# A change to a kernel

A Trainium2 kernel in Tile. Each change is traced through the code before it is run; then its result is given, and at the end why.

## The inputs

From the reference program:

~~~python
D_MODEL = 1024
BATCH = 1
SEQ = 256
DEPTH = 1
HEAD_DIM = 128
MOBA_HEADS = 6
MOBA_BLOCK = 256
MOBA_TOPK = 3
MOBA_QCHUNK = 32
GMLP_GROUPS = 6
GMLP_GROUP_DIM = 128
GMLP_CHUNK = 128
XATTN_HEADS = 4
MEM_LEN = 256
ROPE_THETA = 500000.0
ROT_DIM = HEAD_DIM // 4
EPS = 1e-6
A_WIDTH = MOBA_HEADS * HEAD_DIM
B_WIDTH = GMLP_GROUPS * GMLP_GROUP_DIM
C_WIDTH = XATTN_HEADS * HEAD_DIM
IN_SPLITS = (A_WIDTH, A_WIDTH, A_WIDTH, A_WIDTH, B_WIDTH, B_WIDTH, B_WIDTH, C_WIDTH, C_WIDTH, D_MODEL, D_MODEL, D_MODEL)
IN_WIDTH = 4 * A_WIDTH + 3 * B_WIDTH + 2 * C_WIDTH + 3 * D_MODEL
kernel_name = "hybrid_moba_gmlp_xattn_gated_layer"
_drawn_inputs = setup_inputs
def setup_inputs(seed: int = 0) -> dict:
    key = jax.random.key(seed)
    ks = jax.random.split(key, 16)
    f32 = jnp.float32
    def nrm(k, shape, fan_in):
        return jax.random.normal(k, shape, f32) * (fan_in ** -0.5)
    def gain(k, shape):
        return 1.0 + 0.1 * jax.random.normal(k, shape, f32)
    return {
        "x": jax.random.normal(ks[0], (BATCH, SEQ, D_MODEL), f32),
        "mem": jax.random.normal(ks[1], (BATCH, MEM_LEN, D_MODEL), f32),
        "norm_g": gain(ks[2], (DEPTH, D_MODEL)),
        "mem_norm_g": gain(ks[3], (DEPTH, D_MODEL)),
        "final_norm_g": gain(ks[4], (D_MODEL,)),
        "w_in": nrm(ks[5], (DEPTH, D_MODEL, IN_WIDTH), D_MODEL),
        "w_mem_kv": nrm(ks[6], (DEPTH, D_MODEL, 2 * C_WIDTH), D_MODEL),
        "gmlp_ln_g": gain(ks[7], (DEPTH, B_WIDTH)),
        "w_spatial": nrm(ks[8], (DEPTH, GMLP_GROUPS, GMLP_CHUNK, GMLP_CHUNK), GMLP_CHUNK),
        "b_spatial": gain(ks[9], (DEPTH, GMLP_GROUPS, GMLP_CHUNK)),
        "w_branch_a": nrm(ks[10], (DEPTH, A_WIDTH, D_MODEL), A_WIDTH),
        "w_branch_b": nrm(ks[11], (DEPTH, B_WIDTH, D_MODEL), B_WIDTH),
        "w_branch_c": nrm(ks[12], (DEPTH, C_WIDTH, D_MODEL), C_WIDTH),
        "w_out": nrm(ks[13], (DEPTH, D_MODEL, D_MODEL), D_MODEL),
    }
def setup_inputs(seed=0):
    import zlib
    import numpy as np
    out = dict(_drawn_inputs(seed))
    spreads = {}
    factors = {'mem_norm_g': 8.0, 'gmlp_ln_g': 2.676, 'b_spatial': 4.25}
    for name, (base, spread) in spreads.items():
        noise = np.random.default_rng([zlib.crc32(name.encode()), seed]).standard_normal(out[name].shape)
        drawn = base * np.exp(spread * noise) if base else spread * noise
        out[name] = __import__('jax').numpy.asarray(drawn.astype(out[name].dtype))
    for name, factor in factors.items():
        out[name] = (out[name] * factor).astype(out[name].dtype)
    return out
~~~

## The kernel

This version passes the check below. Parts that the changes do not touch are left out, as marked.

~~~python
from contextlib import ExitStack
import numpy as np
import concourse.bass as bass
import concourse.tile as tile
from concourse import mybir
from concourse._compat import with_exitstack
from concourse.masks import make_identity
F32 = mybir.dt.float32
F32R = mybir.dt.float32r
BF16 = mybir.dt.bfloat16
AF = mybir.ActivationFunctionType
OP = mybir.AluOpType
AX = mybir.AxisListType
PSUM = bass.MemoryType.PSUM
D = 1024
S = 256
KD = D // 128
HA, GB, HC = 6, 6, 4
AW, BW, CW = 768, 768, 512
EPS = 1e-6
SCALE = 128 ** -0.5
NEG = -3.0e38
CH = 1024
PIECE = 2 * CH
NG = 2 * KD
LATE, LATER = range(26, 27), 1
PAD = 16
PITCH = PIECE + PAD
SPAN = {"fea": 2.78, "st": 1.365}
AHEAD = 1.2
ORDER = (1, 2, 5, 3, 6, 7, 4)
FAST = 5
SEQUENCE = ("qc0 . qc1 qc2 qc3 . q0 k0 . q1 . . k1 q2 . k2 q3 k3 . . q4 k4 . . q5 k5 . . ga0 ga1 . ga2 ga3 . . "
            "ga4 ga5 . . gc0 . gc1 . gc2 gc3 . ub4 ub5 . . gb4 gb5 . . w00 w01 . . w10 w11 . w02 w12 . . w03 w04 "
            ". . w05 w13 . . w14 w15 . w06 w07 . w16 w17")
def plan():
    p = [("mvk", 0), ("vvb", 0)]
    st = [("st", (g, i)) for g in range(FAST) for i in ORDER]
    for what in SEQUENCE.split():
        if what == ".":
            p.append(st.pop(0))
        elif what[0] == "w":
            p.append(("br", (int(what[1]), int(what[2]))))
        else:
            p.append((what[:-1], int(what[-1])))
    assert not st, len(st)
    return p
TOK = ("vvb",)
HALVES = [("v", 0), ("k", 0), ("k", 1), ("v", 1), ("v", 2), ("k", 2), ("v", 3), ("k", 3), ("v", 4), ("k", 4), ("v", 5),
          ("k", 5), ("k", 6), ("k", 7), ("v", 6), ("v", 7)]
PLAN = plan()
PE, DVE, ACT, POOL, QUEUE = range(5)
RATE = (1.0, .93, .93, 1.0, 1.0)
class Units:
    def __init__(self, start, ahead, margin):
        self.t, self.ahead, self.margin = [start] * 5, ahead, margin
        self.todo, self.end, self.pe, self.room = [], {}, {}, 0.0
    def add(self, name, e, us, fn, after=(), first=False, wait=0.0, due=10 ** 6):
        self.todo.insert(0 if first else len(self.todo), (name, e, us, fn, tuple(after), wait, due))
    def chain(self, name, *parts, after=(), due=10 ** 6, first=False):
        for i, (e, us, fn) in enumerate(parts):
            n = name if i == len(parts) - 1 else f"{name}.{i}"
            self.add(n, e, us, fn, after, due=due[i] if isinstance(due, list) else due, first=first)
            after = [n]
    def run(self, e, us, ready=0.0):
        self.t[e] = max(self.t[e], ready) + us * RATE[e]
        if e == POOL:
            self.t[DVE] += 0.4 * us
        return self.t[e]
    def ready(self, after):
        return max([self.end[a] for a in after], default=0.0) + 0.1
    def fits(self, u, i, pe, now):
        name, e, us, fn, after, wait, due = u
# ... lines 74 to 84 left out
    def slot(self, i, pe):
        now, u = self.t[PE], True
        while u:
# ... lines 88 to 90 left out
            if u:
# ... lines 92 to 98 left out
                at = self.ready(after)
                self.end[name] = (at if e is None else self.run(e, us, at)) + wait
                fn()
@with_exitstack
def tile_hybrid_layer(ctx: ExitStack, tc: tile.TileContext, mw, xT, mem, x, fin_g, ln_g, w, ws, w_sp, b_sp, b_spt, rope, out):
    nc = tc.nc
    ctx.enter_context(tc.manual_schedule())
    const = ctx.enter_context(tc.tile_pool(name="const", bufs=1))
    act = ctx.enter_context(tc.tile_pool(name="act", bufs=1))
    wts = ctx.enter_context(tc.tile_pool(name="wts", bufs=1))
    work = ctx.enter_context(tc.tile_pool(name="work", bufs=2))
    psum = ctx.enter_context(tc.tile_pool(name="psum", bufs=1, space=PSUM))
    V = {}
    def slot_tile(name, shape, tag, dt=F32):
        V[name] = act.tile(shape, dt, name=name, tag=tag)
        return V[name]
    def pair(name, tag, n):
        t = slot_tile(name, [128, n, 2, S], tag, F32R)
        V[name + "h"], V[name + "l"] = t[:, :, 0, :], t[:, :, 1, :]
        return V[name + "h"], V[name + "l"]
    def bank():
        return psum.tile([128, 512], F32, name="aux", tag="aux", bufs=4)
    def acc_bank():
        return psum.tile([128, 512], F32, name="acc", tag="acc", bufs=4)
    def tsl(t):
        return slice(t * 128, (t + 1) * 128)
    def hsl(h):
        return slice(h * 128, (h + 1) * 128)
    LOPAD = 64
    RAW, SPL, LEAD, JT = 3, 5, 4, 2
    raw, hi, lo = {}, {}, {}
# ... lines 130 to 146 left out
    PLAIN = [c for c, k in enumerate(chunks) if k[0] != "st"]
    place = {c: divmod(m, 2) for m, c in enumerate(PLAIN)}
    def raw_alloc(j):
        raw[j] = wts.tile([128, PIECE], F32, name="raw", tag="raw", bufs=RAW)
    def load_part(j, a, b):
        src = bass.AP(tensor=w.tensor, offset=w.offset + (j - 4) * 128 * PITCH + a, ap=[[PITCH, 128], [1, b - a]])
        nc.sync.dma_start(raw[j][:, a:b], src)
    def load(j):
        raw_alloc(j)
        parts = 2 if 13 <= j < 22 else 1
        for i in range(parts):
            load_part(j, i * PIECE // parts, (i + 1) * PIECE // parts)
    def block(g, i, h):
        return bass.AP(tensor=ws.tensor, offset=ws.offset + (4 * g + i) * 128 * PITCH + h * CH, ap=[[PITCH, 128], [1, CH]])
    def form_tile(i):
        if f"form{i}" not in V:
            V[f"form{i}"] = (wts if i == 0 else act).tile([128, PIECE], F32, name=f"form{i}", tag=("f0", "mr")[i])
        return V[f"form{i}"]
    def form_half(i, h):
        return form_tile(i)[:, h * CH:(h + 1) * CH]
    def form_load(i, g, b, h):
        nc.sync.dma_start(form_half(i, h), block(g, b, h))
    def form_add(i, g, b, h):
        nc.gpsimd.dma_start(form_half(i, h), block(g, b, h), accum_op=OP.add)
    def form_sum(i, g, b, h):
        nc.vector.tensor_tensor(form_half(i, h), form_half(i, h), form_half(1 - i, h), OP.add)
        U.run(DVE, 1.23)
    FORMS = {1: (0, 0), 5: (0, 1), 6: (0, 3), 4: (0, 2), 2: (1, 2), 7: (1, 1), 3: (1, 3)}
    def buf(g, i):
        return FORMS[i][0] ^ (g % 2)
    HOW = {5: (form_add, 8.0), 7: (form_add, 8.0), 4: (form_add, 8.0), 6: (form_sum, 1.5)}
    def split_alloc(c):
        if "hi" not in V:
            for n, pad in (("hi", 0), ("lo", LOPAD)):
                if pad:
                    wts.tile([128, pad], F32, name=n + "pad", tag=n + "pad")
                V[n] = wts.tile([128, SPL, CH], F32R, name=n, tag=n)
        hi[c], lo[c] = V["hi"][:, c % SPL, :], V["lo"][:, c % SPL, :]
    def source(c):
        if c in place:
            q, h = place[c]
            return raw[q][:, h * CH:(h + 1) * CH]
        _, g, i, h = chunks[c]
        return form_half(buf(g, i), h)
    def split_hi(c, a=0, b=CH):
        nc.scalar.activation(hi[c][:, a:b], source(c)[:, a:b], AF.Copy)
    def split_lo(c, a=0, b=CH):
        nc.vector.tensor_tensor(lo[c][:, a:b], source(c)[:, a:b], hi[c][:, a:b].bitcast(F32),
                                OP.subtract)
    def split(c):
        split_alloc(c)
        split_hi(c)
        split_lo(c)
    def split2(src, dh, dl):
        nc.scalar.activation(dh, src, AF.Copy)
        nc.vector.tensor_tensor(dl, src, dh.bitcast(F32), OP.subtract)
    XW = S + 512
    st = [act.tile([128, NG + 4 * XW], F32, name="st0", tag="p1"), act.tile([128, 4 * XW], F32, name="st1", tag="p2")]
    gain = st[0][:, 0:NG]
    gains = const.tile([128, NG], F32, name="gains")
    def st_k(k, a, b):
        o = (NG if k < 4 else 0) + (k % 4) * XW
        return st[k // 4][:, o + a:o + b]
    def slice_k(k, a, b):
        row = NG + XW + 512
        return bass.AP(tensor=mw.tensor, offset=mw.offset + 128 * row * k + a, ap=[[row, 128], [1, b - a]])
    def load_st(queue, k, a, b):
        o = 0 if k < 4 else -NG - 4 * XW
        a, b = (a and a + NG, b + NG) if k == 0 else (a, b)
        src = slice_k(k, a, b)
        o += NG + k * XW if k else 0
        queue.dma_start(st[k // 4][:, o + a:o + b], src)
    def mem_k(k):
        return st_k(k, 0, S)
    def load_wk(queue, k, n=1, a=0, b=512):
        row = NG + XW + 512
        o = (XW if k else NG + XW) + a
        src = bass.AP(tensor=mw.tensor, offset=mw.offset + 128 * row * k + o, ap=[[row, 128], [128 * row, n], [1, b - a]])
        dst = raw[2 + k // 4].rearrange("p (k n) -> p k n", k=4)
        queue.dma_start(dst[:, k % 4:k % 4 + n, a:b], src)
    def load_last(queue):
        row = NG + XW + 512
        src = bass.AP(tensor=mw.tensor, offset=mw.offset + 128 * row * (KD - 2), ap=[[row, 128], [128 * row, 2], [1, XW]])
        queue.dma_start(st[1][:, 2 * XW:4 * XW].rearrange("p (k n) -> p k n", k=2), src)
    def load_x(parts=1):
        slot_tile("xk", [128, 2, D], "xr")
        for i in range(parts):
            rows = slice(2 * i // parts, 2 * (i + 1) // parts)
            nc.sync.dma_start(V["xk"][:, rows, :], x[:, 0:2 * D].rearrange("p (t d) -> p t d", t=2)[:, rows, :])
    def load_x_row(t):
        if t == 0:
            slot_tile("xk", [128, 2, D], "mr")
        nc.sync.dma_start(V["xk"][:, t, :], x[:, t * D:t * D + D])
    def load_xt(i):
        if i == 0:
            slot_tile("xt", [128, KD, S], "xr")
        nc.sync.dma_start(V["xt"][:, 4 * i:4 * i + 4, :].rearrange("p k s -> p (k s)"), xT[:, 4 * i * S:4 * (i + 1) * S])
# ... lines 244 to 266 left out
    def load_mem():
        for t, g in enumerate(("och", "ocl")):
            slot_tile(f"mm{t}", [128, D], g)
            nc.sync.dma_start(V[f"mm{t}"], mem[:, t * D:t * D + D])
    ones = const.tile([128, 128], F32R, name="ones")
    eps = const.tile([128, 1], F32, name="eps")
    ident = const.tile([128, 128], F32, name="ident")
# ... lines 274 to 283 left out
    def join_pair(name, h):
        if h % 2 == 0:
            V["j" + name] = work.tile([128, 2, S], F32, name="jt", tag="jt", bufs=JT)
        return V["j" + name]
    rstd = const.tile([128, 2], F32, name="rstd")
    rstm = const.tile([128, 2], F32, name="rstm")
    ssx = const.tile([128, 2], F32, name="ssx")
    ssm = const.tile([128, 2], F32, name="ssm")
    bc = {}
    def row_squares(src, acc):
        nc.scalar.activation(src, src, AF.Square, accum_out=acc)
    rts = const.tile([128, 4], F32, name="rts")
    def rms_rows(acc, dst, rt):
        return (ACT, 0.35, lambda: nc.scalar.activation(rt, acc, AF.Sqrt, bias=eps, scale=1.0 / D)), \
            (DVE, 0.2, lambda: nc.vector.reciprocal(dst, rt))
    def rms_diag(r, name):
        bc["d" + name] = dg = work.tile([128, 2, 2, 128], F32R, name="dg", tag="jt", bufs=JT)
        for t in range(2):
            nc.vector.tensor_scalar(dg[:, 0, t, :], ident, r[:, t:t + 1], None, op0=OP.mult)
            nc.vector.scalar_tensor_tensor(dg[:, 1, t, :], ident, r[:, t:t + 1], dg[:, 0, t, :].bitcast(F32),
                                           op0=OP.mult, op1=OP.subtract)
    def rms_bcast(name):
        bc["p" + name] = bank()
        for i in range(2):
            nc.tensor.matmul(bc["p" + name][:, 0:S], ones, bc["d" + name][:, i].rearrange("p t s -> p (t s)"),
                             start=i == 0, stop=i == 1)
    def rms_out(name):
        bc[name] = work.tile([128, S], F32, name="bc", tag="ssq", bufs=1)
        nc.scalar.activation(bc[name], bc["p" + name][:, 0:S], AF.Copy)
    def rms_all(name, r):
        return (DVE, 1.2, lambda: rms_diag(r, name)), (PE, 0.24, lambda: rms_bcast(name)), \
            (ACT, 0.4, lambda: rms_out(name))
    def gain_hi(src, g, dh):
        nc.scalar.activation(dh, src, AF.Copy, scale=g)
    def gain_lo(src, g, dh, dl):
        nc.vector.scalar_tensor_tensor(dl, src, g, dh.bitcast(F32), op0=OP.mult, op1=OP.subtract)
    def split_mem(k, dve=False):
        g = gain[:, KD + k:KD + k + 1]
        if dve:
            nc.vector.tensor_scalar(mh[:, k, :], mem_k(k), g, None, op0=OP.mult)
        else:
            gain_hi(mem_k(k), g, mh[:, k, :])
        gain_lo(mem_k(k), g, mh[:, k, :], ml[:, k, :])
    def weight_half(c, i):
        what, k = chunks[c][1 + i]
        return st_k(k, S, XW) if what == "v" else raw[2 + k // 4][:, (k % 4) * 512:(k % 4) * 512 + 512]
    def half_hi(c, i, a=0, b=512):
        nc.scalar.activation(hi[c][:, i * 512 + a:i * 512 + b], weight_half(c, i)[:, a:b], AF.Copy)
    def half_lo(c, i):
        o = slice(i * 512, i * 512 + 512)
        nc.vector.tensor_tensor(lo[c][:, o], weight_half(c, i), hi[c][:, o].bitcast(F32), OP.subtract)
    def split_mvk(c):
        split_alloc(c)
        for k in {6: (6, 7), 7: ()}.get(c, (c,)):
            split_mem(k, c < 3)
        for i in range(2):
            for a, b in (((0, 256), (256, 512)) if i == 0 and c < 2 else ((0, 512),)):
                half_hi(c, i, a, b)
            half_lo(c, i)
# ... lines 343 to 346 left out
    U = Units(4.5, AHEAD, 1.8)
    now = [0]
    def mm3(p, s_hi, s_lo, m_hi, m_lo, first, last):
        nc.tensor.matmul(p, s_hi, m_hi, start=first, stop=False)
        nc.tensor.matmul(p, s_hi, m_lo, start=False, stop=False)
        nc.tensor.matmul(p, s_lo, m_hi, start=False, stop=last)
    def scaled_lo(dl, p, f, dh):
        nc.vector.scalar_tensor_tensor(dl, p, f, dh.bitcast(F32), op0=OP.mult, op1=OP.subtract)
    def sub_lo(dl, p, dh):
        nc.vector.tensor_tensor(dl, p, dh.bitcast(F32), OP.subtract)
    def later(name, e, us, fn, *args, after=(), due=10 ** 6):
        U.add(name, e, us, lambda: fn(*args), after=list(after) + [f"c{now[0]}"], first=True, due=due)
# ... lines 359 to 407 left out
    def sums(i):
        n = V["xt"]
        a11, a12, a21, a22 = (n[:, 4 * k:4 * k + 4, tsl(t)] for t in range(2) for k in range(2))
        o, x, y, op = ((a22, a21, a22, OP.subtract), (a21, a11, a21, OP.subtract), (a11, a22, a11, OP.subtract),
                       (a12, a11, a12, OP.add))[i]
        nc.vector.tensor_tensor(o, x, y, op)
    def sums_hi(i):
        if "sh" not in V:
            pair("s", "x2", KD)
        nc.scalar.activation(V["sh"][:, 4 * i:4 * i + 4, :], V["xt"][:, 4 * i:4 * i + 4, :], AF.Copy)
    def sums_lo(i):
        ks = slice(4 * i, 4 * i + 4)
        sub_lo(V["sl"][:, ks, :], V["xt"][:, ks, :], V["sh"][:, ks, :])
    GATE = {2: 0, 3: 1, 4: 2}
    TOKENS = {1: ("n", 0, 0), 2: ("n", 4, 0), 3: ("s", 4, 0), 4: ("n", 4, 1), 5: ("s", 4, 1), 6: ("s", 0, 0),
              7: ("s", 0, 1)}
    def block_of(g, o, t):
        if g in GATE:
            return sig[2 * GATE[g] + o][:, t, :]
        if g == 0:
            return V["vb"][:, t, 0:512] if o else V["va"][:, t, 256:768]
        return V[("ut", "gt")[o]][:, t, :]
    def mm_st(c):
# ... lines 431 to 433 left out
        key = ("st", g, "a" if i in (1, 6, 7, 4) else "b")
        first = half == 0 and i in (1, 2, 5)
        if first:
            acc[key] = acc_bank() if g < 3 else bank()
        p = acc[key]
# ... lines 439 to 451 left out
        for a in range(2):
            k = 2 * half + a
            for j, (x, wt) in enumerate(((sh, hi), (sh, lo), (sl, hi))):
                nc.tensor.matmul(p, x[:, k0 + k, tsl(t)], wt[c][:, a * 512:(a + 1) * 512],
                                 start=first and a + j == 0, stop=half == 1 and a + j == 3, skip_group_check=True)
        if half == 0:
            return
# ... lines 459 to 471 left out
        def gate(o, after, due):
            y = sig[2 * gi + o]
            U.add(f"sgm{g}{o}", ACT, 1.1, lambda: nc.scalar.activation(y, y, AF.Sigmoid), after=["silu"] + after, due=due)
        if g == 4 and i == 7:
            gate(0, [f"w12_{g}", f"w22_{g}"], at_br[0, 7])
        elif g == 4 and i == 4:
            gate(1, [f"w11_{g}", f"p{g}4"], at_br[1, 7])
            pair("y", "n2", KD)
        elif gi is not None and i == 4:
            for o in range(2):
                gate(o, [f"w11_{g}", f"w12_{g}", f"w22_{g}", f"p{g}4"] + ([] if gi else [f"c{at_br[o, 0]}"]), at_br[o, 3 * gi + 2] - 1)
    def cross_tile():
        if "cx" not in V:
            slot_tile("cx", [128, 3, HC, S], "p2")
    def evict_mv():
        cross_tile()
        for t in range(2):
            h = V["cx"][:, 2, 2 * t:2 * t + 2, :].rearrange("p a b -> p (a b)")
            nc.scalar.activation(h, acc["mv", 0][t], AF.Copy, scale=rstm[:, t:t + 1])
    def evict_v(c, o):
        slot_tile("va", [128, 2, AW], "v0")
        slot_tile("vb", [128, 2, BW], "vb")
        for t in range(2):
            p = acc["vvb", o][t]
            nc.scalar.activation(V["va"][:, t, 0:256], p[:, 0:256], AF.Copy)
            nc.scalar.activation(V["vb"][:, t, 512:768], p[:, 256:512], AF.Copy)
            U.end[f"vvb.{o}"] = U.run(ACT, 0.8, U.end[f"c{c}"])
    def mm_fea(c):
        _, name, h = chunks[c]
        src = V["n"]
        p = acc_bank()
        pa, pb = p[:, 0:S], p[:, S:2 * S]
        long = [(p, hi[c][:, hsl(k)], src[:, k].rearrange("p a s -> p (a s)")) for k in range(KD)]
        short = [(pa, lo[c][:, hsl(k)], src[:, k, 0, :]) for k in range(KD)]
        passes = short + long if place[c][1] else long + short
        for i, (o, wt, m) in enumerate(passes):
            nc.tensor.matmul(o, wt, m, start=i == 0, stop=i == len(passes) - 1, skip_group_check=True)
        join_half(name, h, c, p)
    def join_half(name, h, c, p):
        pa, pb = p[:, 0:S], p[:, S:2 * S]
        def join(dst):
            if name == "mk":
                U.chain(f"mk{h}", (ACT, 0.4, lambda: nc.scalar.activation(dst, pa, AF.Copy)),
                        (DVE, 0.42, lambda: nc.vector.tensor_tensor(dst, dst, pb, OP.add)), after=[f"c{c + (h > 0)}"],
                        due=(7, 9, 9, 10)[h])
                return
            nc.scalar.activation(dst, pa, AF.Copy)
            U.end[f"e{c}{h}"] = U.run(ACT, 0.4, U.end[f"c{c}"])
            later(f"{name}{h}", DVE, 0.42, lambda: nc.vector.tensor_tensor(dst, dst, pb, OP.add), after=[f"e{c}{h}"],
                  due=c + 1)
        if name in ("q", "k"):
            if name == "q" and h == 0:
                slot_tile("qk", [128, HA, 2, S], "p1")
            join(V["qk"][:, h, int(name == "k"), :])
        elif name in ("qc", "mk"):
            i = int(name == "mk")
            cross_tile()
            join(V["cx"][:, i, h, :])
            if h % 2:
                n, high, low = (("qc", "och", "sg0"), ("mk", "ocl", "sg1"))[i]
                hs = slice(h - 1, h + 1)
                u = V["cx"][:, i, hs, :]
                def hi_part():
                    if n + "h" not in V:
                        slot_tile(n + "h", [128, HC, S], high, F32R)
                        slot_tile(n + "l", [128, HC, S], low, F32R)
                    nc.scalar.activation(V[n + "h"][:, hs, :], u, AF.Copy)
                if i:
                    U.add(f"mkf{h}", DVE, 0.7, lambda: nc.vector.tensor_tensor(
                        u, u, bc["m"][:, None, :].to_broadcast([128, 2, S]), OP.mult),
                        after=[f"mk{h - 1}", f"mk{h}", "mrms"], first=True)
                U.chain(f"{name}l{h}", (ACT, 0.62, hi_part),
                        (DVE, 0.7, lambda: sub_lo(V[n + "l"][:, hs, :], u, V[n + "h"][:, hs, :])),
                        after=[f"mkf{h}"] if i else [f"qc{h - 1}", f"qc{h}", "mrow"], first=True,
                        due=10 ** 6 if i else c + 4)
        elif name == "ub":
            if h == 4:
                slot_tile("ub", [128, 2, S], "ub")
            join(V["ub"][:, h - 4, :])
        elif name in ("ga", "gc"):
            if h == 0:
                slot_tile(name, [128, HA if name == "ga" else HC, S], name)
            join(V[name][:, h, :])
        elif name == "gb":
            g = join_pair(name, h)
            join(g[:, h % 2, :])
            if h % 2:
                u = V["ub"]
                U.chain(f"gbs{h // 2}", (ACT, 0.62, lambda: nc.scalar.activation(g, g, AF.Silu)),
                        (DVE, 0.69, lambda: nc.vector.tensor_tensor(u, u, g, OP.mult)),
                        after=[f"gb{h - 1}", f"gb{h}", "exps"], due=c + 4)
    mask = const.tile([128, 256], F32, name="mask")
    def setup_consts():
        slot_tile("trig", [128, 2, S], "trig")
        nc.sync.dma_start(V["trig"], rope)
        for i in range(4):
            nc.gpsimd.memset(mask[:, 64 * i:64 * i + 64], 0.0)
        for i in range(2):
            m = mask[:, 128 + 64 * i:192 + 64 * i]
            nc.gpsimd.affine_select(out=m, in_=m, pattern=[[-1, 64]], base=-64 * i, channel_multiplier=1,
                                    compare_op=OP.is_ge, fill=NEG)
    def rows(a, n):
        return bass.AP(tensor=a.tensor, offset=a.offset, ap=[[0, 128], [1, n]])
    def load_lng():
        slot_tile("lng", [128, BW], "lng")
        nc.sync.dma_start(V["lng"], rows(ln_g, BW))
    def load_wsp():
        slot_tile("wsp", [128, GB, 128], "trig")
        nc.sync.dma_start(V["wsp"], w_sp)
        nc.sync.dma_start(b_col, b_spt)
    def cut_wsp():
        for g in range(GB):
            wsp = V["wsp"][:, g, :]
            nc.gpsimd.affine_select(out=wsp, in_=wsp, pattern=[[1, 128]], base=0, channel_multiplier=-1,
                                    compare_op=OP.is_ge, fill=0.0)
    def load_bsb():
        slot_tile("bsb", [128, 2, 128], "lng")
        src = bass.AP(tensor=b_sp.tensor, offset=b_sp.offset + 4 * 128, ap=[[0, 128], [1, S]])
        nc.sync.dma_start(V["bsb"].rearrange("p g t -> p (g t)"), src)
    for name, at in (("x0", 14.0), ("x1", 17.0), ("xt0", 21.5), ("xt1", 24.0), ("mem", 33.5)):
        U.end["load_" + name] = at
    for t in range(2):
        U.add(f"xsq{t}", ACT, 1.25, lambda t=t: row_squares(V["xk"][:, t, :], ssx[:, t:t + 1]), after=[f"load_x{t}"],
              due=2 + t)
    U.chain("xrow", *rms_rows(ssx, rstd, rts[:, 0:2]), after=["xsq0", "xsq1"], due=3)
    U.add("xdiag", DVE, 1.2, lambda: rms_diag(rstd, "x"), after=["xrow"], due=3)
    def norm_k(k):
        z = V["xt"][:, k, :]
        nc.vector.scalar_tensor_tensor(z, z, gains[:, k:k + 1], bc["px"][:, 0:S], op0=OP.mult, op1=OP.mult)
    def norm_hi(i):
        if i == 0:
            pair("n", "n2", KD)
        nc.scalar.activation(V["nh"][:, 2 * i:2 * i + 2, :], V["xt"][:, 2 * i:2 * i + 2, :], AF.Copy)
    def norm_lo(i):
        ks = slice(2 * i, 2 * i + 2)
        sub_lo(V["nl"][:, ks, :], V["xt"][:, ks, :], V["nh"][:, ks, :])
    for k in range(KD):
        U.add(f"nm{k}", DVE, 0.42, lambda k=k: norm_k(k), after=["xrms.1", f"load_xt{k // 4}"] + ["s9"] * (k > 3), due=6 if k < 4 else 7)
    for i in range(KD // 2):
        U.chain(f"nx{i}", (ACT, 0.62, lambda i=i: norm_hi(i)), (DVE, 0.7, lambda i=i: norm_lo(i)),
                after=[f"nm{2 * i}", f"nm{2 * i + 1}"] + ["s11"] * (i == 3), due=(6, 6, 8, 9)[i])
    U.chain("sum", *[(DVE, 0.69, lambda i=i: sums(i)) for i in range(4)], after=["nx3"], due=[12, 13, 14, 15])
    for i in range(2):
        U.chain(f"sx{i}", (ACT, 1.05, lambda i=i: sums_hi(i)), (DVE, 1.28, lambda i=i: sums_lo(i)), after=["sum"],
                due=18 - i)
    for t in range(2):
        U.add(f"msq{t}", ACT, 1.25, lambda t=t: row_squares(V[f"mm{t}"], ssm[:, t:t + 1]),
              after=["load_mem"])
    U.chain("mrow", *rms_rows(ssm, rstm, rts[:, 2:4]), after=["msq0", "msq1"])
    U.add("consts", POOL, 1.3, setup_consts, after=["sx0"], wait=6.0)
    U.add("gmlp", None, 0, load_lng, after=["lns"], wait=8.0)
    U.add("wsp", None, 0, load_wsp, after=["rout2"], wait=8.0)
    U.add("cut", POOL, 1.6, cut_wsp, after=["wsp"])
    U.add("bsb", None, 0, load_bsb, after=["lna0", "lna1"], wait=8.0)
    def load_fin():
        slot_tile("fing", [128, D], "ga")
        nc.sync.dma_start(V["fing"], rows(fin_g, D))
    def mid_tile():
        if "mid" not in V:
            slot_tile("mid", [128, HC, 512], "xr")
    def rope_move(r, back):
        mid_tile()
        rows = V["mid"][:, 0 if r == 1 else HC - 1, 0:S]
        for i in range(4):
            part, own = rows[32 * i:32 * i + 32, :], V["qk"][0:32, 2 * r + i // 2, i % 2, :]
            nc.sync.dma_start(*((own, part) if back else (part, own)))
    def rope_pair(r):
        x, sh = (V["mid"][:, 0 if r == 1 else HC - 1, i * S:i * S + S] for i in range(2))
        nc.vector.stream_shuffle(sh, x, [(i + 16) % 32 for i in range(32)])
        nc.vector.tensor_tensor(sh, sh, V["trig"][:, 1, :], OP.mult)
        nc.vector.tensor_tensor(x, x, V["trig"][:, 0, :], OP.mult)
        nc.vector.tensor_tensor(x, x, sh, OP.add)
    def transpose4(p, blocks):
        for j, src in enumerate(blocks):
            nc.tensor.transpose(p[:, hsl(j)], src, ident)
    ST = {}
    def softmax_max(mx):
        nm = work.tile([128, 2], F32, name="nm", tag="nm", bufs=4)
        nc.vector.tensor_scalar(nm, mx, -SCALE, None, op0=OP.mult)
        return nm
    def softmax_exp(kind, h):
        nm, srcs = ST[kind + "m", h]
        sm = work.tile([128, 2], F32, name="sm", tag="sm", bufs=4)
        p = ST.get((kind + "s", h, "p"))
        if p is None:
            p = work.tile([128, 512], F32, name="p", tag="p", bufs=3)
        off = [0, srcs[0].shape[-1], srcs[0].shape[-1] + srcs[1].shape[-1]]
        for t in range(2):
            nc.scalar.activation(p[:, off[t]:off[t + 1]], srcs[t], AF.Exp, bias=nm[:, t:t + 1], scale=SCALE if kind == "c" else -1.0,
                                 accum_out=sm[:, t:t + 1])
        ST[kind, h] = (p, sm, off)
    def softmax_sum(kind, h):
        ST[kind + "r", h] = work.tile([128, 2], F32, name="rc", tag="rc", bufs=3)
        nc.vector.reciprocal(ST[kind + "r", h], ST[kind, h][1])
    def softmax_norm(kind, h):
        p, _, off = ST[kind, h]
        for t in range(2):
            pt = p[:, off[t]:off[t + 1]]
            nc.scalar.activation(pt, pt, AF.Copy, scale=ST[kind + "r", h][:, t:t + 1])
    def a_scores(h):
        q = V["qk"][:, h]
        ST["as", h] = ps = bank()
        nc.tensor.matmul(ps[:, 0:128], q[:, 0, 0:128], q[:, 1, 0:128], start=True, stop=True)
        high, low = (parts()[:, 1, 768 * i + 384 * (h % 2):768 * i + 384 * (h % 2) + 384] for i in range(2))
        mm3(ps[:, 128:384], high[:, 0:128], low[:, 0:128], high[:, 128:384], low[:, 128:384], True, True)
    def a_max(h):
        ps = ST["as", h]
        ST["as", h, "p"] = sc = work.tile([128, 512], F32, name="p", tag="p", bufs=3)
        nm = work.tile([128, 2], F32, name="nm", tag="nm", bufs=4)
        for t, (a, b) in enumerate(((0, 128), (128, 384))):
            m = mask[:, 128:256] if t == 0 else mask
            nc.vector.tensor_tensor_reduce(sc[:, a:b], ps[:, a:b], m, -SCALE, -NEG, OP.add, OP.min,
                                           nm[:, t:t + 1])
        ST["am", h] = (nm, (sc[:, 0:128], sc[:, 128:384]))
    def a_pT(h):
        p = ST["a", h][0]
        ST["ap", h] = bank()
        transpose4(ST["ap", h], [p[:, hsl(j)] for j in range(3)])
    def parts():
        if "parts" not in V:
            slot_tile("parts", [128, 2, 1536], "p2", F32R)
        return V["parts"]
    def qk_split(r, low):
        src = V["qk"][:, 2 * r:2 * r + 2].rearrange("p h a s -> p h (a s)")[:, :, 128:2 * S]
        high, rest = (parts()[:, 1, 768 * i:768 * i + 768].rearrange("p (h s) -> p h s", h=2) for i in range(2))
        if low:
            sub_lo(rest, src, high)
        else:
            nc.scalar.activation(high, src, AF.Copy)
    def va_split(low):
        if low:
            sub_lo(V["val"], V["va"][:, 0, :], V["vah"])
        else:
            t = parts()
            V["vah"], V["val"] = t[:, 0, 0:AW], t[:, 0, AW:2 * AW]
            nc.scalar.activation(V["vah"], V["va"][:, 0, :], AF.Copy)
    def a_pT_out(h, low):
        if low:
            ST["aTl", h] = work.tile([128, S], F32R, name="atl", tag="jt", bufs=JT)
            sub_lo(ST["aTl", h], ST["ap", h][:, 0:S], ST["aT", h])
            return
        ST["aT", h] = work.tile([128, S], F32R, name="ath", tag="pt", bufs=3)
        ST["aT1", h] = work.tile([128, 128], F32, name="at1", tag="pt1", bufs=2)
        nc.scalar.activation(ST["aT", h], ST["ap", h][:, 0:S], AF.Copy)
        nc.scalar.activation(ST["aT1", h], ST["ap", h][:, S:384], AF.Copy)
    def a_pv(h):
        ST["ao", h] = ps = bank()
        mm3(ps[:, 0:S], V["vah"][:, hsl(h)], V["val"][:, hsl(h)], ST["aT", h], ST["aTl", h], True, False)
        nc.tensor.matmul(ps[:, 128:256], V["va"][:, 1, hsl(h)], ST["aT1", h], start=False, stop=True)
    def a_out(h):
        nc.scalar.activation(V["qk"][:, h, 0, :], ST["ao", h][:, 0:S], AF.Copy)
    def back(stage, n):
        n -= 3 if stage == "p" else 2
        return [] if n < 0 else [f"c{stage}{n}" if n < HC else f"a{stage}{n - HC}"]
    b_col = const.tile([128, GB], F32, name="b_col")
    lst = const.tile([128, 2, 2], F32, name="lst")
    lrs = const.tile([128, 2], F32, name="lrs")
    lrt = const.tile([128, 2], F32, name="lrt")
    def ln_stats():
        for t in range(2):
            st = work.tile([128, 2, 6], F32, name="bst", tag="bst")
            for i in range(2):
                nc.vector.bn_stats(st[:, i, :], V["vb"][:, t, 384 * i:384 * (i + 1)])
            nc.vector.bn_aggr(lst[:, t, :], st)
    U.add("lns", DVE, 2.4, ln_stats, after=["vvb.0", "w12_0", "w22_0"])
    HEADS = [f"as{h}" for h in range(HA)] + [f"cs{h}" for h in range(HC)]
    U.chain("lnr", (ACT, 1.6, lambda: nc.scalar.activation(lrt, lst[:, :, 1], AF.Sqrt, bias=eps, scale=1.0)),
            (DVE, 0.2, lambda: nc.vector.reciprocal(lrs, lrt)), after=["lns"] + HEADS)
    U.add("sqrts", None, 0, lambda: None, after=["mrow"])
    U.chain("mrms", *rms_all("m", rstm), after=["mrow"])
    def ln_centre(t):
        vb = V["vb"][:, t, :]
        nc.vector.scalar_tensor_tensor(vb, vb, lst[:, t, 0:1], V["lng"], op0=OP.subtract, op1=OP.mult)
    def ln_scale(t):
        nc.scalar.activation(V["vb"][:, t, :], V["vb"][:, t, :], AF.Copy, scale=lrs[:, t:t + 1])
    def c_scores(h):
        ST["cs", h] = ps = bank()
        for t in range(2):
            mm3(ps[:, t * S:(t + 1) * S], V["qch"][:, h, tsl(t)], V["qcl"][:, h, tsl(t)], V["mkh"][:, h, :],
                V["mkl"][:, h, :], True, True)
    def c_max(h):
        ps = ST["cs", h]
        mx = work.tile([128, 2], F32, name="mx", tag="mx", bufs=3)
        nc.vector.tensor_reduce(mx, ps.rearrange("p (t k) -> p t k", t=2), axis=AX.X, op=OP.max)
        ST["cm", h] = (softmax_max(mx), (ps[:, 0:256], ps[:, 256:512]))
    def c_pT(h):
        p = ST["c", h][0]
        ST["cp", h] = bank()
        transpose4(ST["cp", h], [p[:, hsl(j)] for j in (0, 2, 1, 3)])
    def mv_split(m, low):
        if (m, low) == (0, False):
            V["mvh"] = [slot_tile(f"mvh{t}", [128, 512], g, F32R) for t, g in enumerate(("v1", "ub"))]
            slot_tile("mvl", [128, 2, 512], "gc", F32R)
        src = V["cx"][:, 2, 2 * m:2 * m + 2, :].rearrange("p a b -> p (a b)")
        if low:
            sub_lo(V["mvl"][:, m, :], src, V["mvh"][m])
        else:
            nc.scalar.activation(V["mvh"][m], src, AF.Copy)
    for m in range(2):
        U.chain(f"mvs{m}", (ACT, 0.62, lambda m=m: mv_split(m, False)), (DVE, 0.7, lambda m=m: mv_split(m, True)),
                after=["mve"] + ([f"mvs{m - 1}"] if m else []))
    def c_pT_out(h, low):
        if low:
            ST["cTl", h] = work.tile([128, 512], F32R, name="ptl", tag="jt", bufs=JT)
            sub_lo(ST["cTl", h], ST["cp", h], ST["cT", h])
        else:
            ST["cT", h] = work.tile([128, 512], F32R, name="pth", tag="pt", bufs=3)
            nc.scalar.activation(ST["cT", h], ST["cp", h], AF.Copy)
    def c_pv(h):
        p, low = ST["cT", h], ST["cTl", h]
        ST["co", h] = ps = bank()
        for m in range(2):
            ks = slice(m * S, (m + 1) * S)
            mm3(ps[:, 0:S], V["mvh"][m][:, hsl(h)], V["mvl"][:, m, hsl(h)], p[:, ks], low[:, ks], m == 0, m == 1)
    def c_out(h):
        if "oc" not in V:
            mid_tile()
            V["oc"] = V["mid"][:, 1:3, :].rearrange("p a (b s) -> p (a b) s", b=2)
        nc.scalar.activation(V["oc"][:, h, :], ST["co", h][:, 0:S], AF.Copy)
    for h in range(HC):
        U.chain(f"cs{h}", (PE, 0.72, lambda h=h: c_scores(h)), (DVE, 0.9, lambda h=h: c_max(h)),
                (ACT, 1.15, lambda h=h: softmax_exp("c", h)),
                after=[f"qcl{h | 1}", f"mkl{h | 1}", "sqrts"] + back("p", h))
        U.chain(f"cn{h}", (DVE, 0.2, lambda h=h: softmax_sum("c", h)), (ACT, 0.85, lambda h=h: softmax_norm("c", h)),
                after=[f"cs{h}"])
        U.chain(f"cp{h}", (PE, 0.44, lambda h=h: c_pT(h)), (ACT, 0.62, lambda h=h: c_pT_out(h, False)),
                (DVE, 0.7, lambda h=h: c_pT_out(h, True)), after=[f"cn{h}"] + back("v", h))
        U.chain(f"cv{h}", (PE, 0.74, lambda h=h: c_pv(h)), (ACT, 0.4, lambda h=h: c_out(h)), after=[f"cp{h}", "mvs1"])
    U.chain("vas", (ACT, 0.85, lambda: va_split(False)), (DVE, 0.95, lambda: va_split(True)), after=["w11_0", "mvs1", "mkl1", "mkl3", "qcl3"])
    for h in range(HA):
        if h % 2 == 0:
            r = h // 2
            U.add(f"rin{r}", QUEUE, 1.6, lambda r=r: rope_move(r, False), wait=8.5,
                  after=[f"{n}{i}" for i in (h, h + 1) for n in "qk"] + ["consts"] + ([f"rout{r - 2}"] if r > 1 else []))
            U.add(f"rp{r}", DVE, 1.65, lambda r=r: rope_pair(r), after=[f"rin{r}"])
            U.add(f"rout{r}", QUEUE, 1.6, lambda r=r: rope_move(r, True), after=[f"rp{r}"], wait=6.5)
            U.chain(f"qks{r}", (ACT, 0.85, lambda r=r: qk_split(r, False)), (DVE, 0.95, lambda r=r: qk_split(r, True)),
                    after=[f"rout{r}", "vas.0"] + [f"as{h - 1}.0"] * (r > 0))
        U.chain(f"as{h}", (PE, 0.59, lambda h=h: a_scores(h)), (DVE, 0.9, lambda h=h: a_max(h)),
                (ACT, 1.0, lambda h=h: softmax_exp("a", h)), after=[f"qks{h // 2}", "sqrts"] + back("p", HC + h))
        U.chain(f"an{h}", (DVE, 0.2, lambda h=h: softmax_sum("a", h)), (ACT, 0.75, lambda h=h: softmax_norm("a", h)),
                after=[f"as{h}"])
        U.chain(f"ap{h}", (PE, 0.33, lambda h=h: a_pT(h)), (ACT, 0.62, lambda h=h: a_pT_out(h, False)), (DVE, 0.42, lambda h=h: a_pT_out(h, True)),
                after=[f"an{h}"] + back("v", HC + h))
        U.chain(f"av{h}", (PE, 0.59, lambda h=h: a_pv(h)), (ACT, 0.4, lambda h=h: a_out(h)), after=[f"ap{h}", "w11_0", "p04", "vas"])
    U.add("exps", ACT, 1.4, lambda: nc.scalar.preload_act_table(AF.Silu), after=["lnr"])
    for name, n in (("gc", HC), ("ga", HA)):
# ... lines 819 to 821 left out
    for t in range(2):
        U.chain(f"lna{t}", (DVE, 1.0, lambda t=t: ln_centre(t)), (ACT, 0.9, lambda t=t: ln_scale(t)), after=["lnr", "gmlp"],
                due=[at_br[0, 0] - 10 + t, at_br[0, 0] - 8 + t])
    def mix_unit(i):
        ST["mp", i] = p = bank()
        pv = p.rearrange("p (g t s) -> p g t s", g=2, t=2)
        for a in range(2):
            g = 2 * i + a
            for t in range(2):
                nc.tensor.matmul(pv[:, a, t, :], V["vb"][:, t, hsl(g)], V["wsp"][:, g, :],
                                 start=True, stop=True)
    def mix_tok(i):
        ST["mp", i] = p = bank()
        for a in range(2):
            g = 2 * i + a
            nc.tensor.matmul(p[:, a * S:a * S + S].rearrange("p (t s) -> p t s", t=2), V["wsp"][:, g, :],
                             V["vb"][:, :, hsl(g)], start=True, stop=True)
    def mix_gate(i, a):
        g = 2 * i + a
        pv, u = ST["mp", i][:, a * S:a * S + S].rearrange("p (t s) -> p t s", t=2), V["ut"][:, :, hsl(g)]
        nc.vector.scalar_tensor_tensor(u, pv, b_col[:, g:g + 1], u, op0=OP.add, op1=OP.mult)
    def turn_b(i):
        ST["bt", i] = p = bank()
        transpose4(p, [V["ut"][:, t, hsl(2 * i + a)] for a in range(2) for t in range(2)])
    def mix_bias(i):
        pv = ST["mp", i].rearrange("p (g t s) -> p g t s", g=2, t=2)
        ST["mix", i] = tmp = work.tile([128, 2, 2, 128], F32, name="mt2", tag="p", bufs=3)
        for a in range(2):
            b = V["bsb"][:, a, None, :].to_broadcast([128, 2, 128])
            nc.vector.tensor_tensor(tmp[:, a], pv[:, a], b, OP.add)
    def gate_unit(src, g):
        nc.vector.tensor_tensor(src, src, g, OP.mult)
    def two_split(name, views, after, due=10 ** 6):
        def hi_part():
            src, dh, _ = views()
            nc.scalar.activation(dh, src, AF.Copy)
        def lo_part():
            src, dh, dl = views()
            nc.vector.tensor_tensor(dl, src, dh.bitcast(F32), OP.subtract)
        U.chain(name, (ACT, 0.6, hi_part), (DVE, 0.68, lo_part), after=after, due=due)
    def alloc(*specs):
        def fn():
            for s in specs:
                slot_tile(*s)
        return fn
    def alloc_a():
        slot_tile("ah", [128, HA, S], "ga", F32R)
        low = slot_tile("al0", [128, 4, S], "gc", F32R), slot_tile("al1", [128, 2, S], "v1", F32R)
        V["al"] = [low[0][:, 0:2, :], low[0][:, 2:4, :], low[1]]
    U.add("oaTa", None, 0, alloc_a, after=["ga_0", "ga_1", "ga_2", "gc_0", "gc_1", f"av{HA - 1}"])
    last_st = max(c for c in range(n_br) if chunks[c][0] == "st")
    for i in range(3):
        hs = slice(2 * i, 2 * i + 2)
        U.add(f"ga_{i}", DVE, 0.69, lambda hs=hs: gate_unit(V["qk"][:, hs, 0, :], V["ga"][:, hs, :]),
              after=[f"av{2 * i}", f"av{2 * i + 1}", "gas"], due=at_br[0, 0] - 6)
        two_split(f"oaT{i}", lambda i=i, hs=hs: (V["qk"][:, hs, 0, :], V["ah"][:, hs, :], V["al"][i]),
                  [f"ga_{i}", "oaTa"], due=at_br[0, 0] - 4 + i)
    U.add("ocTa", None, 0, alloc(("och", [128, HC, S], "och", F32R), ("ocl", [128, HC, S], "ocl", F32R)),
          after=[f"cs{h}" for h in range(HC)])
    U.chain("gts", (ACT, 1.1, lambda: nc.scalar.activation(V["gt"], V["gt"], AF.Silu)),
            (DVE, 1.25, lambda: nc.vector.tensor_tensor(V["ut"], V["ut"], V["gt"], OP.mult)),
            due=[at_br[0, 0] - 4, at_br[0, 0] - 3], after=["exps", "w11_1", "w12_1", "w22_1", "p14"])
    for i in range(2):
        U.chain(f"mix{i}", (PE, 0.87, lambda i=i: mix_tok(i)), (DVE, 0.42, lambda i=i: mix_gate(i, 0)),
                (DVE, 0.42, lambda i=i: mix_gate(i, 1)), due=[at_br[0, 3] - 7 + i, at_br[0, 3] - 5 + i, at_br[0, 3] - 5 + i], after=["lna0", "lna1", "cut", "gts"])
    U.chain("mix2", (PE, 0.87, lambda: mix_unit(2)), (DVE, 0.85, lambda: mix_bias(2)), after=["lna0", "lna1", "cut", "bsb"])
    U.add("mg2", DVE, 0.69, lambda: nc.vector.tensor_tensor(
        V["ub"].rearrange("p g s -> p (g s)"), V["ub"].rearrange("p g s -> p (g s)"),
        ST["mix", 2].rearrange("p g t s -> p (g t s)"), OP.mult),
        after=["mix2", "gbs2"], due=chunks.index(("fea", "gb", 5)) + 5)
    U.add("obTa", None, 0, alloc(("obh", [128, GB, S], "vb", F32R), ("obl", [128, GB, S], "v0", F32R)),
          after=["mix0", "mix1", "mix2"])
    for i in range(2):
        hs = slice(2 * i, 2 * i + 2)
        U.add(f"bt{i}", PE, 0.44, lambda i=i: turn_b(i), after=[f"mix{i}", "obTa"], due=at_br[0, 3] - 4 + i)
        two_split(f"obT{i}", lambda i=i, hs=hs: (ST["bt", i].rearrange("p (g s) -> p g s", g=2), V["obh"][:, hs, :],
                                                 V["obl"][:, hs, :]), [f"bt{i}"], due=at_br[0, 3] - 2 + i)
    two_split("obT2", lambda: (V["ub"], V["obh"][:, 4:6, :], V["obl"][:, 4:6, :]), ["mg2", "obTa"], due=at_br[0, 3])
    for i in range(2):
# ... lines 901 to 903 left out
        two_split(f"ocT{i}", lambda hs=hs: (V["oc"][:, hs, :], V["och"][:, hs, :], V["ocl"][:, hs, :]),
                  [f"gc_{i}", "ocTa", f"c{at_br[0, 0]}"], due=at_br[0, 6] - 2)
    U.add("fin", None, 0, load_fin, after=[f"c{n_br - 2}"], wait=8.0)
    BR = [("a", k) for k in range(HA)] + [("b", k) for k in range(GB)] + [("c", k) for k in range(HC)]
    def y_units(half, i, after):
        k = slice(4 * half + 2 * i, 4 * half + 2 * i + 2)
        def turn():
            ST["y", half, i] = bank()
            transpose4(ST["y", half, i], [sig[half][:, t, hsl(2 * i + a)] for a in range(2) for t in range(2)])
            split2(ST["y", half, i].rearrange("p (k s) -> p k s", k=2), V["yh"][:, k, :], V["yl"][:, k, :])
            U.run(DVE, 0.7, U.run(ACT, 0.62, U.t[PE]))
        U.add(f"yt{half}{i}", PE, 0.44, turn, after=after, due=n_br + 1 if half else at_br[1, 6])
    def mm_br(c):
# ... lines 917 to 937 left out
    ss = const.tile([128, 2, 4], F32, name="ss")
    fb = const.tile([128, 4], F32, name="fb")
    def residual_parts():
        V["identr"] = work.tile([128, 128], F32R, name="identr", tag="ssq", bufs=1)
        nc.scalar.activation(V["identr"], ident, AF.Copy)
        V["xks"] = [work.tile([128, 256], F32R, name="xks", tag="jt", bufs=JT) for _ in range(2)]
        split2(V["xk"][:, 1, 768:D], *V["xks"])
# ... lines 945 to 957 left out
    def out_part(col, t, a, b, i):
        z = V["xk"][:, t, col * 512 + a:col * 512 + b]
        if (col, t, a) == (1, 1, 256):
            z = acc[col, t, a][:, a:b]
        else:
            nc.vector.tensor_tensor(z, acc[col, t, a][:, a:b], z, OP.add)
        jk = work.tile([128, 512], F32, name="jk", tag="p", bufs=3)
        nc.scalar.activation(jk[:, 0:b - a], z, AF.Square, accum_out=ss[:, t, i:i + 1])
    def out_gain(t, a, b):
        z = V["xk"][:, t, a:b]
        nc.gpsimd.tensor_tensor(z, z, V["fing"][:, a:b], OP.mult)
    def out_bias(t, n):
        s = ss[:, t, 0:1]
        if n == 3:
            nc.vector.tensor_tensor(fb[:, 2:3], s, ss[:, t, 1:2], OP.add)
            s = fb[:, 2:3]
        nc.vector.tensor_scalar(fb[:, t:t + 1], s, 1.0 / D, EPS, op0=OP.mult, op1=OP.add)
    def out_store(t, n):
        rt = work.tile([128, 1], F32, name="rt1", tag="rt1")
        nc.scalar.activation(rt, ss[:, t, n - 1:n], AF.Sqrt, bias=fb[:, t:t + 1], scale=1.0 / D)
        rf = work.tile([128, 1], F32, name="rf", tag="rf")
# ... lines 979 to 1010 left out
        U.room = sum(SPAN.get(k[0], 2.73) for k in chunks[c:c + LEAD])
# ... lines 1012 to 1051 left out
    assert not U.todo, [u[0] for u in U.todo]
# ... lines 1053 to 1074 left out
def padded(a):
    return np.concatenate([a, np.zeros((*a.shape[:-1], PAD), np.float32)], axis=-1)
def kernel(x, mem, norm_g, mem_norm_g, final_norm_g, w_in, w_mem_kv, gmlp_ln_g, w_spatial, b_spatial,
# ... lines 1078 to 1080 left out
    def tr(a):
        return a[0].T.reshape(KD, 128, S).transpose(1, 0, 2)
# ... lines 1083 to 1090 left out
    def tok(m):
        return m.reshape(2, 4, 128, 512).transpose(0, 2, 1, 3).reshape(-1)
# ... lines 1093 to 1124 left out
    cs, sn = np.cos(ang).astype(np.float32), np.sin(ang).astype(np.float32)
    rope = np.tile(np.stack([np.concatenate([cs, cs]), np.concatenate([-sn, sn])], axis=1), (4, 1, 1))
# ... lines 1127 to 1141 left out
    for nm, a in arrays.items():
        feed[f"in_{nm}_dram"] = a
        args.append(nc.dram_tensor(f"in_{nm}_dram", a.shape, mybir.dt.from_np(a.dtype), kind="ExternalInput").ap())
    args.append(nc.dram_tensor("out_0_dram", (128, 2, D), F32, kind="ExternalOutput").ap())
# ... lines 1146 to 1151 left out
~~~

## The check

Each version is built for the chip and then run in the instruction-level simulator with its race detector on. The run must end, and the outputs must be finite and agree with the reference within bounds. A version can fail by a data race, a semaphore race, a deadlock, NaN or inf, wrong values, a read of memory that it has not written, or a refusal by the build. The simulator fills memory that was never written with NaN and refuses most reads of bytes that still belong to an earlier tile. Tile gives a tile its slot at its first write; tiles of one tag take their slots in the order in which the code first writes them, while other ready work may be reordered; a deadlock over slots is found when the kernel is built.

## Change 1, to the kernel above

~~~diff
--- before.py
+++ after.py
@@ -536,13 +536,9 @@
                         slot_tile(n + "h", [128, HC, S], high, F32R)
                         slot_tile(n + "l", [128, HC, S], low, F32R)
                     nc.scalar.activation(V[n + "h"][:, hs, :], u, AF.Copy)
-                if i:
-                    U.add(f"mkf{h}", DVE, 0.7, lambda: nc.vector.tensor_tensor(
-                        u, u, bc["m"][:, None, :].to_broadcast([128, 2, S]), OP.mult),
-                        after=[f"mk{h - 1}", f"mk{h}", "mrms"], first=True)
                 U.chain(f"{name}l{h}", (ACT, 0.62, hi_part),
                         (DVE, 0.7, lambda: sub_lo(V[n + "l"][:, hs, :], u, V[n + "h"][:, hs, :])),
-                        after=[f"mkf{h}"] if i else [f"qc{h - 1}", f"qc{h}", "mrow"], first=True,
+                        after=[f"{name}{h - 1}", f"{name}{h}"] + ["mrow"] * (1 - i), first=True,
                         due=10 ** 6 if i else c + 4)
         elif name == "ub":
             if h == 4:
@@ -738,7 +734,7 @@
     U.chain("lnr", (ACT, 1.6, lambda: nc.scalar.activation(lrt, lst[:, :, 1], AF.Sqrt, bias=eps, scale=1.0)),
             (DVE, 0.2, lambda: nc.vector.reciprocal(lrs, lrt)), after=["lns"] + HEADS)
     U.add("sqrts", None, 0, lambda: None, after=["mrow"])
-    U.chain("mrms", *rms_all("m", rstm), after=["mrow"])
+    U.chain("mrms", *rms_all("m", rstm), after=["mrow", "mkl1", "mkl3", "qcl3"])
     def ln_centre(t):
         vb = V["vb"][:, t, :]
         nc.vector.scalar_tensor_tensor(vb, vb, lst[:, t, 0:1], V["lng"], op0=OP.subtract, op1=OP.mult)
@@ -751,9 +747,12 @@
                 V["mkl"][:, h, :], True, True)
     def c_max(h):
         ps = ST["cs", h]
+        ST["cs", h, "p"] = sc = work.tile([128, 512], F32, name="p", tag="p", bufs=3)
         mx = work.tile([128, 2], F32, name="mx", tag="mx", bufs=3)
-        nc.vector.tensor_reduce(mx, ps.rearrange("p (t k) -> p t k", t=2), axis=AX.X, op=OP.max)
-        ST["cm", h] = (softmax_max(mx), (ps[:, 0:256], ps[:, 256:512]))
+        for t in range(2):
+            a, b = t * S, t * S + S
+            nc.vector.tensor_tensor_reduce(sc[:, a:b], ps[:, a:b], bc["m"], 1.0, NEG, OP.mult, OP.max, mx[:, t:t + 1])
+        ST["cm", h] = (softmax_max(mx), (sc[:, 0:256], sc[:, 256:512]))
     def c_pT(h):
         p = ST["c", h][0]
         ST["cp", h] = bank()
@@ -789,9 +788,9 @@
             V["oc"] = V["mid"][:, 1:3, :].rearrange("p a (b s) -> p (a b) s", b=2)
         nc.scalar.activation(V["oc"][:, h, :], ST["co", h][:, 0:S], AF.Copy)
     for h in range(HC):
-        U.chain(f"cs{h}", (PE, 0.72, lambda h=h: c_scores(h)), (DVE, 0.9, lambda h=h: c_max(h)),
+        U.chain(f"cs{h}", (PE, 0.72, lambda h=h: c_scores(h)), (DVE, 1.2, lambda h=h: c_max(h)),
                 (ACT, 1.15, lambda h=h: softmax_exp("c", h)),
-                after=[f"qcl{h | 1}", f"mkl{h | 1}", "sqrts"] + back("p", h))
+                after=[f"qcl{h | 1}", f"mkl{h | 1}", "sqrts", "mrms"] + back("p", h))
         U.chain(f"cn{h}", (DVE, 0.2, lambda h=h: softmax_sum("c", h)), (ACT, 0.85, lambda h=h: softmax_norm("c", h)),
                 after=[f"cs{h}"])
         U.chain(f"cp{h}", (PE, 0.44, lambda h=h: c_pT(h)), (ACT, 0.62, lambda h=h: c_pT_out(h, False)),
~~~

### Trace

1. Hunks in order.
 - `join_half`: the `mkf` unit, an in-place multiply of `V["cx"][:, 1, hs]` by `bc["m"]`, goes. `mkl{h}` now waits on `mk{h-1}`, `mk{h}` only. `qcl{h}` keeps `mrow`.
 - `mrms` gains `mkl1`, `mkl3`, `qcl3`. It touches tag `jt` (dg), one `aux` bank and tag `ssq`.
 - `c_max`: a `p` tile `sc`, then two `tensor_tensor_reduce` into `mx` columns. The exp sources become `sc`.
 - `cs{h}`: DVE cost 1.2, and a wait on `mrms`.

2. Does the new arithmetic give the same scores? `rms_diag` places r on a diagonal, and `ones` times it gives a column value r[key] on every partition. `mk` is [128 head dims, head, key], so the old multiply scaled keys. A score at row query, column k is q·mk[k], so multiplying by `bc["m"]` over 256 columns gives the same number. For t=0 the range is 0:256, for t=1 it is 256:512, and both use `bc["m"]` of 256 columns. `mx` takes max starting from -3e38, `softmax_max` multiplies by -SCALE, and the exp uses `scale=SCALE` for kind "c". The values agree.

3. Does `softmax_exp` find the right tile? It looks up `ST.get((kind + "s", h, "p"))`, which is ("cs", h, "p"), exactly the key `c_max` writes. Source and destination are then the same bytes with the same pattern, on ACT; `row_squares` has this in-place form too. Widths 256 and 256 give off = 0, 256, 512. All 512 columns of `sc` are written by the two reduces first.

4. Operand legality: one PSUM input (`ps`), one SBUF input (`bc["m"]`), both from partition 0, fp32. The Trainium skill allows at most one PSUM tensor input for VectorE, and that holds. `a_max` uses the same instruction with an SBUF output and a [128,1] accumulator, with `min` where this has `max`.

5. Tag `p`, bufs=3: allocation moves from `softmax_exp` to `c_max`. `cs{h}` still waits for `back("p", h)`: cs3 needs cp0, as0 needs cp1. Thus head 3 allocates its tile after head 0's transposes are emitted. `mt2` needs `lna`, which needs `lnr`, which needs all of HEADS. No new holder appears beyond three consecutive heads.

6. Tags `jt` and `ssq`: dg is written at `mrms.0` and read by PE at `mrms.1`. `bc["m"]` now lives until c_max(3). The other printed `ssq` tile is `identr`, from the residual at the end. The later `jt` users cTl follow `cs`, which follows `mrms`. Closed on the printed lines.

7. Unit cycle? `mrms` needs `mkl1`, `mkl3`, `qcl3`; those need `mk*`, `qc*`, `mrow`. None needs `mrms` now. `cs` needs `mrms`. The list of names is acyclic, and `mkl1`, `mkl3`, `qcl3` are names the chain really produces.

8. `cx` slot `p2`: `parts()` replaces it. `vas` waits on `mvs1`, `mkl1`, `mkl3`, `qcl3`, which are all the readers of `cx` (mv, mk, qc). Removing the in-place multiply takes one reader away. Safe.

9. Which waits went with `mkf`? Its list held `mrms`, and `mrms` held `mrow`, which held `msq0` and `msq1`. So `mkl{h}` formerly followed `mrow`. Does it still need that? `hi_part` for mk allocates `slot_tile("mkh", [128, HC, S], "ocl", F32R)`, and `load_mem` uses `zip` order `("och", "ocl")`: mm0 in `och`, mm1 in `ocl`. `act` has bufs=1. So mkh takes the slot holding mm1, which `msq1` reads (and writes in place) with `row_squares(V["mm1"], ...)`. The qc chain, whose `qch` takes `och`, keeps `mrow`; the mk chain loses it.

10. What if `mkl1.0` is emitted before `msq1`? Case one: `load_mem` is already emitted. The first write of mkh on ACT waits for mm1 to be released, which depends on all its accessors, `msq1` included. `msq1` is a later ACT instruction, and ACT is strict FIFO by the Trainium skill, under `manual_schedule`. ACT waits on itself. Case two: `load_mem` comes later. mm1 then waits for mkh's release, which needs `c_scores`. The cs units follow `mrow` and hence `msq1`, while on ACT `msq1` precedes the softmax work and waits for mm1. mkh's last readers are cs units emitted after mm1, and their exps sit behind `msq1`. In either case it is a circle over a slot.

11. Does the schedule emit them in that order? `U.end["load_mem"]` is 33.5, so `msq0` is ready at 33.6, `msq1` ends no earlier than about 36, and both have due 10**6 near the end of the list. `mkl1` is inserted with `first=True`, at the front, and needs only mk0 and mk1, with due 7 and 9. HALVES has 16 entries, two per chunk, so mvk fills chunks 0 to 7, with the last k half in chunk 6, and mk0 follows c6, mk1 follows c7. Clues on time: `xsq0` has load 14.0 and due 2; `nm4` has load 24.0 and due 7. At 2.73 per chunk, c2 near 15 puts c6 near 26 and c7 near 29. mk1 then ends near 30, and `mkl1.0` is ready at or before the time `msq0` is, with higher place in the list. `fits` and `slot` are partly left out, as is the place where `load_mem` is called, so the exact trip cannot be formed; a late c7 or a crowded ACT could put `msq1` first.

12. PSUM `aux`, bufs=4: the `mrms` bank moves later, near the time of qcl3, and is freed by the ACT copy. One bank held briefly, the same total as before. The `cs` bank is freed earlier than before, since the exp no longer reads PSUM.

13. Weighing: arithmetic, operands and `p` lifetime hold. The one lost order is `mkl1.0` after `msq1` on slot `ocl`. By the printed priorities and times, mkl1 likely comes first, which would make a slot deadlock at build. The hidden placement leaves a real chance of a pass. The forecast is a deadlock.

Verdict before the run: it deadlocks (chance of passing: 36 in 100).

### Result

The version deadlocked.

~~~text
DeadlockException: Deadlock detected!
Tile mkh_361 (needed by I-363, InstActivation from kernel.py::538) is waiting for a slot of tag 'ocl' of pool 'act' (bufs=1); all of that tag's slots are held by mm1_298.
Tile raw_431 (needed by I-432, InstDMACopy from kernel.py::153) is waiting for a slot of tag 'raw' (without tag= or offset=, a tile's tag is its name) of pool 'wts' (bufs=3); all of that tag's slots are held by raw_263, raw_294, raw_371.
If the tiles on a line above must be live at the same time, raise bufs= for their tag or give some of them another tag.
  line 1145, in kernel: with tile.TileContext(nc) as tc:
~~~

## Trying a fix

Steps 9 to 11 found it, case one of step 10: `mkh_361`, first written by the ACT copy at line 538, waits for slot `ocl`, held by `mm1_298` until the later `msq1` reads it. `raw_431` waiting at line 153 is likely a consequence. The repair must restore `mrow`.

~~~diff
--- before.py
+++ after.py
@@ -539,5 +539,5 @@
                 U.chain(f"{name}l{h}", (ACT, 0.62, hi_part),
                         (DVE, 0.7, lambda: sub_lo(V[n + "l"][:, hs, :], u, V[n + "h"][:, hs, :])),
-                        after=[f"{name}{h - 1}", f"{name}{h}"] + ["mrow"] * (1 - i), first=True,
+                        after=[f"{name}{h - 1}", f"{name}{h}", "mrow"], first=True,
                         due=10 ** 6 if i else c + 4)
         elif name == "ub":
~~~

`mrow` follows `msq0` and `msq1`, so every access to `mm1` is emitted before `mkh` is first written. The unit graph stays acyclic, because `mrow` needs only those two. The new risk is timing: `mrms` now follows `mkl3` and `qcl3`, so the score units start later, and left-out lines could reuse tags `sg0` and `sg1` before their last readers. Those tiles are used long after the early chunks in `SEQUENCE`, so a pass is likely. Chance of passing: 82 in 100.

The patched version passed the check.

The run confirms that `mrow` before `mkl{h}` removes the deadlock; the patched version was not run on a chip. The patch cures the fault for the check and keeps the scaling in `c_max`. It gives up only splitting `mk` before `mrow`. The forecast calls the delay of `mrms` new, but change 1 brought it: `after=["mrow", "mkl1", "mkl3", "qcl3"]`. Its words on reuse of `sg0` and `sg1` guess at left-out lines.

## Why change 1 failed

A slot of a one-buffer tag goes to the next tile only after every access to the tile that holds it. Under a kept instruction order none of those accesses may sit behind the new tile's first write on the same engine, nor depend in another way on that write. Here both `mkl1.0` and `msq1` run on ACT, so `msq1` behind the first write of `mkh` closes the circle. An access on another engine that depends on nothing behind that write closes no circle. The message gives the held slot, and `tc.manual_schedule()` keeps the order. Before the change, the wait of `mkf{h}` on `mrms`, and through it on `mrow`, protected these lines.

On a chip. The build stops while the instructions are being ordered, so no program exists and nothing reaches a chip.

The trace in hindsight. The forecast was right. Step 9 decided it by listing the waits that left with `mkf`, and step 10's first case is the one reported.

Step 9 misquotes: "`load_mem` uses `zip` order" is false; the code is `enumerate(("och", "ocl"))`, with the same mapping.

Step 11 is false where it puts `msq0` and `msq1` "near the end of the list": they are added before `mrow`, `consts` and all the head units, though still behind `mkl1`, which goes to the front. It also rested on left-out `fits` and `slot` and on estimated times; the result settles its doubt that `msq1` might come first. Step 10's second case did not occur.

Step 8 is false in calling the waits of `vas` all the readers of `cx`: `qcl1` reads `cx` too and is not on that list, nor does `qcl3` wait on it. The pass of the patched version gives no sign of a fault from that gap, and it leaves the conclusions of steps 2 to 8 unrefuted.

To carry over. When a unit or a wait is removed in a manually scheduled kernel, list the waits it carried transitively. Then check each tile that its successors write first against every access to the earlier tile whose slot it takes: with one buffer that is the tile before it in the tag, and with more buffers the circle needs all of them held.
